# Transformer block with retention, differential attention and routed top-two experts

A Trainium2 kernel in raw Bass, and a series of changes to it. Each change is traced through the code, then its result is given.

The kernel modulates its input, projects it, runs retention and differential attention heads, mixes them into `x1`, and routes each token to two of 16 experts before a last normalization. Each engine has its own program, and semaphores with running counts order them; on the Vector engine `mark`, `link` and `wait_marks` count that engine's own steps in `dve_step`. Weight blocks pass through three `ring` buffers, which later hold expert weights together with `B` and half of `M`. In the expert stage the Pool engine gathers 128 token rows per tile into `xg`, the Tensor engine transposes and multiplies them, the Activation and Vector engines finish each step, and the result goes to `y_rows`. Finally the Pool engine gathers each token's two rows into `ygath` by `slot_i`, and they are weighted, added to `x1` and normalized.

## The inputs

The reference program's inputs, by name, type and shape:

~~~text
x: float32 [1, 1024, 1024]
c: float32 [1, 1024]
w_ada: float32 [1, 1024, 6144]
b_ada: float32 [1, 6144]
w_in: float32 [1, 1024, 3584]
w_out: float32 [1, 1024, 1024]
lambda_q1: float32 [1, 64]
lambda_k1: float32 [1, 64]
lambda_q2: float32 [1, 64]
lambda_k2: float32 [1, 64]
diff_subln: float32 [1, 128]
ln_mix_g: float32 [1, 1024]
ln_mix_b: float32 [1, 1024]
ln_ffn_g: float32 [1, 1024]
ln_ffn_b: float32 [1, 1024]
router_w: float32 [1024, 16]
router_b: float32 [16]
w_gate: float32 [1, 16, 1024, 512]
w_up: float32 [1, 16, 1024, 512]
w_down: float32 [1, 16, 512, 1024]
~~~

## The kernel

This version passes the check below. Parts that the changes do not touch are left out, as marked.

~~~python
import math
from contextlib import ExitStack
import concourse.bass as bass
from concourse import mybir
P = 128
D = 1024
S = 1024
NT = S // P
KC = D // P
H = 512
RET_H, DH = 8, 64
PAIRS = RET_H // 2
DIFF_H = 4
NE, NG, EPG = 16, 4, 4
DE = 512
FK = DE // P
MAX_TILES = (2 * S + NE * (P - 1)) // P
IDX_TILES = MAX_TILES + 1
assert IDX_TILES == 1 << 5 and P == 1 << 7
ALPHA = 2.0 ** 0.25
EPS = 1e-5
NEG = -1e30
BIG = 8192.0
LAMBDA_INIT = 0.8 - 0.6 * math.exp(0.0)
CONST_PARTS = [("ident", P), ("causal", P), ("neg_mask", P), ("before", P), ("cos", NT * 32), ("sin", NT * 32),
               ("v_decay", RET_H), ("q_decay", RET_H), ("chunk_decay", PAIRS), ("lower", EPG * EPG), ("steps", NT - 1)]
CONST_AT = {}
_at = 0
for _n, _w in CONST_PARTS:
    CONST_AT[_n] = (_at, _at + _w)
    _at += _w
CONST_W = _at
RING = 3
RQ, RK, RV, RG, DQ, DK, DV = range(7)
BLOCKS = [("ada", 0), ("ada", 1), ("ada", 2), ("ada", 3), ("in", RQ), ("in", RK), ("ada", 6), ("in", RV), ("ada", 7),
          ("in", RG), ("ada", 8), ("in", DV), ("ada", 9), ("in", DQ), ("ada", 4), ("in", DK), ("ada", 5), ("ada", 10),
          ("ada", 11), ("out", 0), ("out", 1)]
ADA_ORDER = [b for k, b in BLOCKS if k == "ada"]
PROJ_ORDER = [b for k, b in BLOCKS if k == "in"]
def slot_use(kind, b):
    n = BLOCKS.index((kind, b))
    return n % RING, n // RING + 1
def build(nc, x, c, w_ada, b_ada, w_in, w_out, lq1, lk1, lq2, lk2, subln, mix_g, mix_b, ffn_g, ffn_b, router_w,
          router_b, w_gate, w_up, w_down, consts, token_ids, out):
    f32, i32 = mybir.dt.float32, mybir.dt.int32
    ALU, ACT, AX = mybir.AluOpType, mybir.ActivationFunctionType, mybir.AxisListType
    z_rows = nc.dram_tensor("z_rows", (S, D), f32)
    slot_ids = nc.dram_tensor("slot_ids", (IDX_TILES * P, 1), i32)
    y_rows = nc.dram_tensor("y_rows", (MAX_TILES * P, D), f32)
# ... lines 50 to 54 left out
    with ExitStack() as ctx:
        def sb(name, shape, dt=f32):
            return ctx.enter_context(nc.sbuf_tensor(name, shape, dt))
        def sem(name):
            return ctx.enter_context(nc.semaphore(name))
        ring = [sb(f"ring{i}", [P, KC, H]) for i in range(RING)]
        A = sb("region_a", [P, 8192])
        B = sb("region_b", [P, 8192])
        C = sb("region_c", [P, 8192])
        M = sb("region_m", [P, 8192])
        V = sb("region_v", [P, 4096])
        cst = sb("cst", [P, CONST_W])
        ones = sb("ones", [P, P])
        g2b = sb("g2b", [P, D])
        b12 = sb("b12", [12, H])
        modcol = sb("modcol", [P, 4, KC])
# ... lines 71 to 73 left out
        def const(name):
            a, b = CONST_AT[name]
            return cst[:, a:b]
# ... lines 77 to 99 left out
        yb = C[:, 3584:4608]
        idx_all = C[:, 4608:4608 + IDX_TILES].bitcast(i32)
        idx_cur = C[:, 4672:4673].bitcast(i32)
        tok_i = C[:, 4680:4680 + NT].bitcast(i32)
# ... lines 104 to 118 left out
        def cols(a, n):
            return small[:, a:a + n]
# ... lines 121 to 143 left out
        psum = ctx.enter_context(nc.psum_tensor("psum", [P, 8, H], f32))
        def bank(i):
            return psum[:, i, :]
        def bank2(i):
            return psum[:, i:i + 2, :].rearrange("p b n -> p (b n)")
# ... lines 149 to 161 left out
        std_ready, xn_ready, turned, hT_act = (
            sem("std_ready"), sem("xn_ready"), sem("turned"), sem("hT_act"))
        hT_dve, proj_done, rot_ready, rotT_done = (
            sem("hT_dve"), sem("proj_done"), sem("rot_ready"), sem("rotT_done"))
        rotT_stored, rs_done, rp_ready, ro_done = (
            sem("rotT_stored"), sem("rs_done"), sem("rp_ready"), sem("ro_done"))
# ... lines 168 to 185 left out
        count_done, ids_zeroed, slots_ready, ids_out = (
            sem("count_done"), sem("ids_zeroed"), sem("slots_ready"), sem("ids_out"))
        ids_in, idx_ready, tok_in, idx_zero = (
            sem("ids_in"), sem("idx_ready"), sem("tok_in"), sem("idx_zero"))
        starts_ready, gathered, xgT_done, hg_stored = (
            sem("starts_ready"), sem("gathered"), sem("xgT_done"), sem("hg_stored"))
        gate_done, up_done, silu_done, he_ready = (
            sem("gate_done"), sem("up_done"), sem("silu_done"), sem("he_ready"))
        heT_done, heT_stored, y_done, y_stored = (
            sem("heT_done"), sem("heT_stored"), sem("y_done"), sem("y_stored"))
        y_out, yg_free, fvar, fstd = (
            sem("y_out"), sem("yg_free"), sem("fvar"), sem("fstd"))
        frstd, fn_ready, ffn_in, dve_step = (
            sem("frstd"), sem("fn_ready"), sem("ffn_in"), sem("dve_step"))
        pool_step = (
            sem("pool_step"))
        av_free = sem("av_free")
        y_zeroed = sem("y_zeroed")
        passed = sem("passed")
        x_in = [sem(f"x_in{i}") for i in range(NT)]
        proj_free = [sem(f"proj_free{i}") for i in range(2)]
        s_done = [sem(f"s_done{i}") for i in range(2)]
        exp_done = [sem(f"exp_done{i}") for i in range(2)]
        xr_in = [sem(f"xr_in{i}") for i in range(2)]
        z_out = [sem(f"z_out{i}") for i in range(2)]
        w_ready = [[sem(f"w_ready{q}{j}") for j in range(3)] for q in range(2)]
        y_in = [[sem(f"y_in{b}{j}") for j in range(2)] for b in range(2)]
        out_done = [sem(f"out_done{i}") for i in range(2)]
        block = ctx.enter_context(nc.Block())
        exp_w = [[ring[0][:], B[:, 0:4096].rearrange("p (k n) -> p k n", k=KC),
                  B[:, 4096:8192].rearrange("p (k n) -> p k n", k=FK)],
                 [ring[1][:], ring[2][:], M[:, 0:4096].rearrange("p (k n) -> p k n", k=FK)]]
        def bc(ap, shape, at):
            for d in at:
                ap = ap.unsqueeze(d)
            return ap.broadcast_to(shape)
        def keys(qb):
            return (qb + 1) * P
        def mod_bank(b):
            return bank(2 if b in (0, 1, 2, 3, 6, 7, 8, 9, 4) else 7)
        def used_up(kind, b):
            if kind == "ada":
                return mod_done, ADA_ORDER.index(b) + 1
            if kind == "in":
                return proj_done, NT * (PROJ_ORDER.index(b) + 1)
            return o_done, NT
        @block.sync
        def _(sp):
            for n, (kind, b) in enumerate(BLOCKS):
                s, _ = slot_use(kind, b)
                if n >= RING:
                    sp.wait_ge(*used_up(*BLOCKS[n - RING]))
                src = {"ada": w_ada_v, "in": w_in_v, "out": w_out_v}[kind][:, :, b * H:(b + 1) * H]
                sp.dma_start(ring[s][:], src).then_inc(slot_loaded[s], 16)
            def load_expert(e, q):
                gate = w_gate[0][bass.ds(e, 1)].rearrange("o (k p) n -> p (o k) n", p=P)
                up = w_up[0][bass.ds(e, 1)].rearrange("o (k p) n -> p (o k) n", p=P)
                down = w_down[0][bass.ds(e, 1)].rearrange("o (k p) n -> p (o k) n", p=P)
                for j, src in enumerate((gate, up, down)):
                    sp.dma_start(exp_w[q][j], src).then_inc(w_ready[q][j], 16)
            sp.wait_ge(mod_done, len(ADA_ORDER))
            sp.wait_ge(s_done[1], NT * DIFF_H)
            load_expert(0, 0)
            sp.wait_ge(o_done, NT)
            load_expert(1, 1)
            sp.wait_ge(starts_ready, 1)
            with sp.Fori(1, NE // 2) as i:
                for q in range(2):
                    end = sp.value_load(ts_i[0:1, bass.ds(i * 2 + (q - 1), 1)], min_val=1, max_val=MAX_TILES)
                    sp.wait_ge(y_done, end)
                    load_expert(i * 2 + q, q)
        @block.gpsimd
        def _(pool):
            pool.dma_start(craw, c.rearrange("o (p k) -> (o p) k", k=KC)).then_inc(small_in, 16)
            pool.dma_start(cst[:], consts).then_inc(consts_in, 16)
            pool.dma_start(b12[:], b_ada[0].rearrange("(b n) -> b n", n=H)).then_inc(small_in, 16)
            for i, v in enumerate((lq1, lk1, lq2, lk2)):
                pool.dma_start(lamv[:, i, :], v[0].partition_broadcast(P)).then_inc(small_in, 16)
            pool.dma_start(subg[:], subln[0].partition_broadcast(P)).then_inc(small_in, 16)
            pool.dma_start(rw[:], router_w.rearrange("(k p) e -> p k e", p=P)).then_inc(small_in, 16)
            pool.dma_start(router_bc[:], router_b.partition_broadcast(P)).then_inc(small_in, 16)
            pool.memset(g2b[:], 0.0).then_inc(pool_step, 1)
            pool.wait_ge(pool_step, 1)
            for g in range(NE, MAX_TILES):
                pool.dma_start(y_rows.ap()[g * P:(g + 1) * P, :], g2b[:]).then_inc(y_zeroed, 16)
            pool.wait_ge(av_done, NT * DIFF_H)
            pool.dma_start(ln_g, mix_g[0].partition_broadcast(P)).then_inc(ln_in, 16)
            pool.dma_start(ln_b, mix_b[0].partition_broadcast(P)).then_inc(ln_in, 16)
            pool.wait_ge(ln_in, 32)
            for t in range(NT):
                pool.wait_ge(un_ready, t + 1)
                pool.tensor_tensor(x1[:, t], u[:, t % 2], ln_g, ALU.mult).then_inc(pool_step, 1)
                pool.wait_ge(pool_step, t + 2)
                pool.tensor_tensor(x1[:, t], x1[:, t], ln_b, ALU.add).then_inc(x1_ready, 1)
            pool.wait_ge(x1_ready, NT)
            pool.memset(idx_all, 0).then_inc(idx_zero, 1)
            pool.wait_ge(idx_zero, 1)
            pool.dma_start(slot_ids.ap().rearrange("(p g) o -> p (g o)", p=P), idx_all).then_inc(ids_zeroed, 16)
            pool.dma_start(tok_i, token_ids).then_inc(tok_in, 16)
            pool.wait_ge(ids_zeroed, 16)
            pool.wait_ge(tok_in, 16)
            pool.wait_ge(slots_ready, 1)
            for t in range(NT):
                for j in range(2):
                    pool.indirect_dma_start(slot_ids.ap(), bass.IndirectOffsetOnAxis(ap=id_at[:, j, t:t + 1], axis=0),
                                            tok_i[:, t:t + 1], None).then_inc(ids_out, 16)
            pool.wait_ge(ids_out, 16 * 2 * NT)
            pool.dma_start(idx_all, slot_ids.ap().rearrange("(p g) o -> p (g o)", p=P)).then_inc(ids_in, 16)
            pool.wait_ge(ids_in, 16)
            pool.wait_ge(starts_ready, 1)
            total = pool.value_load(ts_i[0:1, NE:NE + 1], min_val=NE, max_val=MAX_TILES)
            with pool.Fori(0, total + 1) as g:
                pool.wait_ge(xgT_done, g)
                pool.tensor_copy(idx_cur, idx_all[:, bass.ds(g, 1)]).then_inc(idx_ready, 1)
                pool.wait_ge(idx_ready, g + 1)
                pool.sem_inc(passed, 1)
                pool.indirect_dma_start(xg, None, z_rows.ap(),
                                        bass.IndirectOffsetOnAxis(ap=idx_cur, axis=0)).then_inc(gathered, 16)
                pool.wait_ge(gathered, g * 16 + 16)
            pool.dma_start(ln_g, ffn_g[0].partition_broadcast(P)).then_inc(ffn_in, 16)
            pool.dma_start(ln_b, ffn_b[0].partition_broadcast(P)).then_inc(ffn_in, 16)
            pool.wait_ge(y_out, total * 16)
            pool.sem_inc(passed, 1)
            def final_affine(t):
                pool.wait_ge(fn_ready, t + 1)
                pool.tensor_tensor(fin[:, t % 2, 0], fin[:, t % 2, 0], ln_g, ALU.mult).then_inc(pool_step, 1)
                pool.wait_ge(pool_step, NT + 2 * t + 2)
                if t >= 2:
                    pool.wait_ge(out_done[t % 2], 16 * (t // 2))
                pool.tensor_tensor(fin[:, t % 2, 1], fin[:, t % 2, 0], ln_b, ALU.add).then_inc(pool_step, 1)
                pool.wait_ge(pool_step, NT + 2 * t + 3)
                pool.dma_start(out_v[:, t], fin[:, t % 2, 1]).then_inc(out_done[t % 2], 16)
            for t in range(NT):
                if t >= 2:
                    pool.wait_ge(yg_free, t - 1)
                for j in range(2):
                    pool.indirect_dma_start(ygath[:, t % 2, j], None, y_rows.ap(),
                                            bass.IndirectOffsetOnAxis(ap=slot_i[:, j, t:t + 1], axis=0)
                                            ).then_inc(y_in[t % 2][j], 16)
                if t == 0:
                    pool.wait_ge(ffn_in, 32)
                if t >= 1:
                    final_affine(t - 1)
            final_affine(NT - 1)
            for b in range(2):
                pool.wait_ge(out_done[b], 16 * NT // 2)
        @block.scalar
        def _(act):
# ... lines 334 to 355 left out
            def from_projection(g, dst, func=ACT.Copy, scale=1.0):
                act.wait_ge(proj_done, g + 1)
                nc.scalar.activation(dst, bank(g % 2), func, scale=scale).then_inc(proj_free[g % 2], 1)
# ... lines 359 to 367 left out
            def exps(i):
                for q in range(2):
                    act.wait_ge(max_ready, 2 * i + q + 1)
                    if i >= 2:
                        act.wait_ge(aT_done, i - 1)
                    nc.scalar.activation(probs[:, i % 2, q, 0:keys(i // DIFF_H)], bank2(2 * q)[:, 0:keys(i // DIFF_H)],
                                         ACT.Exp, bias=negmax[:, i % 2, q:q + 1], accum_out=zsum[:, i % 2, q:q + 1]
                                         ).then_inc(exp_done[q], 1)
# ... lines 376 to 402 left out
            def routed(t):
# ... lines 404 to 412 left out
                act.wait_ge(z_ready, t + 1)
                act.dma_start(z_rows.ap()[t * P:(t + 1) * P, :], z[:, b]).then_inc(z_out[b], 16)
                act.wait_ge(zT_done, t + 1)
                act.wait_ge(logits_done, t)
                for k in range(4):
                    last = nc.scalar.activation(h2T[:, k], bank(4)[:, k * P:(k + 1) * P], ACT.Identity,
                                                scale=modcol[:, 3, k:k + 1], bias=modcol[:, 2, k:k + 1])
                last.then_inc(h2_act, 1)
            for t in range(NT + 1):
                if t < NT:
                    mixed(t)
                if t >= 1:
                    routed(t - 1)
            act.wait_ge(lmax_ready, 1)
            nc.scalar.activation(r_exp, r_exp, ACT.Exp).then_inc(lexp_done, 1)
            act.wait_ge(starts_ready, 1)
            total = act.value_load(ts_i[0:1, NE:NE + 1], min_val=NE, max_val=MAX_TILES)
            def modulate_gathered():
                for k in range(KC):
                    last = nc.scalar.activation(hgT[:, k], bank2(2)[:, k * P:(k + 1) * P], ACT.Identity,
                                                scale=modcol[:, 3, k:k + 1], bias=modcol[:, 2, k:k + 1])
                last.then_inc(hg_stored, 1)
            act.wait_ge(xgT_done, 1)
            modulate_gathered()
            with act.Fori(0, total) as g:
                act.wait_ge(gate_done, g + 1)
                act.wait_ge(he_ready, g)
                nc.scalar.activation(sg, bank(0), ACT.Silu).then_inc(silu_done, 1)
                act.wait_ge(xgT_done, g + 2)
                modulate_gathered()
                act.wait_ge(y_stored, g + 1)
                act.dma_start(y_rows.ap()[bass.ds(g * P, P), :], yb).then_inc(y_out, 16)
            for t in range(NT):
                b = t % 2
                act.wait_ge(fvar, t + 1)
                nc.scalar.activation(l_std[:, b:b + 1], aggr[:, b, 1:2], ACT.Sqrt, bias=eps_c).then_inc(fstd, 1)
                act.wait_ge(frstd, t + 1)
                if t >= 2:
                    act.wait_ge(pool_step, NT + 2 * (t - 2) + 3)
                nc.scalar.activation(fin[:, b, 0], x1[:, t], ACT.Identity, scale=l_rstd[:, b:b + 1],
                                     bias=l_nb[:, b:b + 1]).then_inc(fn_ready, 1)
        @block.vector
        def _(dve):
            steps = [0]
            def link(ins):
                steps[0] += 1
                ins.then_inc(dve_step, 1)
                dve.wait_ge(dve_step, steps[0])
            def mark(ins):
                steps[0] += 1
                ins.then_inc(dve_step, 1)
            def wait_marks():
                dve.wait_ge(dve_step, steps[0])
            def statistics(src, st, ag, ready):
                mark(nc.vector.bn_stats(st[:, 0:6], src[:, 0:H]))
                mark(nc.vector.bn_stats(st[:, 6:12], src[:, H:D]))
                wait_marks()
                nc.vector.bn_aggr(ag, st.rearrange("p (s n) -> p s n", s=2)).then_inc(ready, 1)
            def invert(sd, ag, rs, nb, ready):
                link(nc.vector.reciprocal(rs, sd))
                nc.vector.tensor_scalar(nb, ag[:, 0:1], rs, -1.0, ALU.mult, ALU.mult).then_inc(ready, 1)
# ... lines 474 to 489 left out
            def ada_sum(b):
                s, uses = slot_use("ada", b)
                w = ring[s]
                dve.wait_ge(slot_loaded[s], 16 * uses)
                link(nc.vector.tensor_scalar(w[:, 0, :], w[:, 0, :], cond[:, 0:1], None, ALU.mult))
                for k in range(1, KC):
                    ins = nc.vector.scalar_tensor_tensor(out=w[:, 0, :], in0=w[:, k, :], scalar=cond[:, k:k + 1],
                                                         in1=w[:, 0, :], op0=ALU.mult, op1=ALU.add)
                    if k < KC - 1:
                        link(ins)
                ins.then_inc(ada_summed, 1)
            def mod_store(b):
                dve.wait_ge(mod_done, ADA_ORDER.index(b) + 1)
                vec, half = b // 2, b % 2
                if vec in (2, 5):
                    dst = (g1b if vec == 2 else g2b[:, :])[:, half * H:(half + 1) * H]
                    nc.vector.tensor_copy(dst, mod_bank(b)).then_inc(mod_stored, 1)
                else:
                    at, one = {0: (0, 0.0), 1: (1, 1.0), 3: (2, 0.0), 4: (3, 1.0)}[vec]
                    nc.vector.tensor_scalar(modcol[:, at, half * 4:half * 4 + 4], mod_bank(b)[:, 0:4], one, None,
                                            ALU.add).then_inc(mod_stored, 1)
# ... lines 511 to 521 left out
            dve.wait_ge(mod_stored, 4)
            for t in range(NT):
                dve.wait_ge(turned, 2 * t + 2)
                for k in range(4, KC):
                    last = nc.vector.tensor_scalar(hT[:, k, t * P:(t + 1) * P],
                                                   bank((2 * t + 1) % 4)[:, (k - 4) * P:(k - 3) * P],
                                                   modcol[:, 1, k:k + 1], modcol[:, 0, k:k + 1], ALU.mult, ALU.add)
                last.then_inc(hT_dve, 1)
            dve.wait_ge(consts_in, 16)
            for i in range(2 * NT):
                t = i % NT
                dve.wait_ge(proj_done, i + 1)
                v = bank(i % 2).rearrange("p (h a d) -> p h a d", h=RET_H, a=2)
                ta = t1.rearrange("p (h a d) -> p h a d", h=RET_H, a=2)
                tb = t2.rearrange("p (h a d) -> p h a d", h=RET_H, a=2)
                sin_b = bc(sin_t[:, t], [P, RET_H, 32], (1,))
                wait_marks()
                dve.wait_ge(rot_ready, i)
                mark(nc.vector.tensor_tensor(ta, v, bc(cos_t[:, t], [P, RET_H, 2, 32], (1, 1)), ALU.mult))
                mark(nc.vector.tensor_tensor(tb[:, :, 0], v[:, :, 1], sin_b, ALU.mult))
                nc.vector.tensor_tensor(tb[:, :, 1], v[:, :, 0], sin_b, ALU.mult).then_inc(proj_free[i % 2], 1)
                wait_marks()
                dve.wait_ge(proj_free[i % 2], i // 2 + 1)
                if 2 <= i < NT:
                    dve.wait_ge(rotT_done, i - 1)
                dst = (qrot[:, t % 2] if i < NT else rk[:, t]).rearrange("p (h a d) -> p h a d", h=RET_H, a=2)
                mark(nc.vector.tensor_tensor(dst[:, :, 0], ta[:, :, 0], tb[:, :, 0], ALU.subtract))
                nc.vector.tensor_tensor(dst[:, :, 1], ta[:, :, 1], tb[:, :, 1], ALU.add).then_inc(rot_ready, 1)
            ada_sum(6)
            for t in range(NT):
                g = 2 * NT + t
                dve.wait_ge(proj_done, g + 1)
                nc.vector.tensor_tensor(vs[:, t].rearrange("p (h d) -> p h d", h=RET_H),
                                        bank(g % 2).rearrange("p (h d) -> p h d", h=RET_H),
                                        bc(const("v_decay"), [P, RET_H, DH], (2,)), ALU.mult
                                        ).then_inc(proj_free[g % 2], 1)
                if t == 4:
                    mod_store(6)
            ada_sum(7)
            mod_store(7)
            ada_sum(8)
            q_dec = const("q_decay").rearrange("p (c r) -> p c r", r=2)
            dve.wait_ge(rot_ready, 2 * NT)
            for n in range(NT):
                dve.wait_ge(rs_done, n + 1)
                dve.wait_ge(ro_done, n)
                mark(nc.vector.tensor_tensor(pm[:, 0], bank(3).rearrange("p (c n) -> p c n", c=PAIRS),
                                             bc(const("causal"), [P, PAIRS, P], (1,)), ALU.mult))
                nc.vector.tensor_tensor(pm[:, 1], bank(4).rearrange("p (c n) -> p c n", c=PAIRS),
                                        bc(const("causal"), [P, PAIRS, P], (1,)), ALU.mult).then_inc(rp_ready, 1)
                if n == 4:
                    mod_store(8)
                dve.wait_ge(ro_done, n + 1)
                o = t1.rearrange("p (c r d) -> p c r d", c=PAIRS, r=2)
                oh = t1.rearrange("p (h d) -> p h d", h=RET_H)
                xc = t2.rearrange("p (h d) -> p h d", h=RET_H)
                sq = qrot[:, 0].rearrange("p (h d) -> p h d", h=RET_H)
                wait_marks()
                for r in range(2):
                    ins = nc.vector.tensor_tensor(o[:, :, r], bank(5 + r)[:, 0:PAIRS * DH].rearrange("p (c d) -> p c d", c=PAIRS),
                                                  bc(q_dec[:, :, r], [P, PAIRS, DH], (2,)), ALU.mult)
                    if r == 0:
                        mark(ins)
                ins.then_inc(ro_free, 1)
                if n < NT - 1:
                    dve.wait_ge(kv_done, n + 1)
                    kv = bank(7).rearrange("p (c n) -> p c n", c=PAIRS)
                    mark(nc.vector.tensor_tensor(state_new[0:DH], kv[0:DH, :, 0:DH], state[0:DH], ALU.add))
                    mark(nc.vector.tensor_tensor(state_new[DH:P], kv[DH:P, :, DH:P], state[DH:P], ALU.add))
                    wait_marks()
                    nc.vector.tensor_tensor(state, state_new, bc(const("chunk_decay"), [P, PAIRS, DH], (2,)), ALU.mult
                                            ).then_inc(state_ready, 1)
                    dve.wait_ge(state_ready, n + 1)
                wait_marks()
                dve.wait_ge(ro_free, n + 1)
                link(nc.vector.tensor_reduce(hsum, oh, AX.X, ALU.add))
                link(nc.vector.tensor_scalar(hsum, hsum, 1.0 / DH, None, ALU.mult))
                link(nc.vector.tensor_tensor(xc, oh, bc(hsum, [P, RET_H, DH], (2,)), ALU.subtract))
                link(nc.vector.tensor_tensor(sq, xc, xc, ALU.mult))
                nc.vector.tensor_reduce(hvar, sq, AX.X, ALU.add).then_inc(rvar_ready, 1)
                dve.wait_ge(rstd_ready, n + 1)
                link(nc.vector.reciprocal(hstd, hstd))
                link(nc.vector.tensor_tensor(xc, xc, bc(hstd, [P, RET_H, DH], (2,)), ALU.mult))
                if n == 0:
                    dve.wait_ge(proj_free[0], 4 * NT // 2)
                    dve.wait_ge(proj_free[1], 4 * NT // 2)
                mark(nc.vector.tensor_tensor(ret_out[:, n], t2, ret_out[:, n], ALU.mult))
            for b in (9, 4, 5, 10):
                ada_sum(b)
                if b == 10:
                    dve.wait_ge(y_zeroed, 16 * (MAX_TILES - NE))
                mod_store(b)
            def maxima(i):
                for q in range(2):
                    dve.wait_ge(s_done[q], i + 1)
                    nc.vector.tensor_reduce(negmax[:, i % 2, q:q + 1], bank2(2 * q)[:, 0:keys(i // DIFF_H)], AX.X, ALU.max,
                                            negate=True).then_inc(max_ready, 1)
            def combine(i):
                b, qb, h = i % 2, i // DIFF_H, i % DIFF_H
                dve.wait_ge(exp_done[0], i + 1)
                dve.wait_ge(exp_done[1], i + 1)
                link(nc.vector.reciprocal(zinv[:, b], zsum[:, b]))
                mark(nc.vector.tensor_copy(r1[:, qb % 2, h:h + 1], zinv[:, b, 0:1]))
                link(nc.vector.scalar_tensor_tensor(out=zinv[:, b, 1:2], in0=zinv[:, b, 1:2], scalar=zsum[:, b, 0:1],
                                                    in1=nlam, op0=ALU.mult, op1=ALU.mult))
                nc.vector.scalar_tensor_tensor(out=probs[:, b, 0, 0:keys(qb)], in0=probs[:, b, 1, 0:keys(qb)],
                                               scalar=zinv[:, b, 1:2], in1=probs[:, b, 0, 0:keys(qb)],
                                               op0=ALU.mult, op1=ALU.add).then_inc(a_ready, 1)
            def heads_out(qb):
                dve.wait_ge(av_done, DIFF_H * (qb + 1))
                o = dif_out[:, qb].rearrange("p (h e) -> p h e", h=DIFF_H)
                nc.vector.tensor_tensor(o, bank(6).rearrange("p (h e) -> p h e", h=DIFF_H),
                                        bc(r1[:, qb % 2], [P, DIFF_H, P], (2,)), ALU.mult).then_inc(av_free, 1)
                dve.wait_ge(av_free, qb + 1)
                link(nc.vector.tensor_tensor(sqt.rearrange("p (h e) -> p h e", h=DIFF_H), o, o, ALU.mult))
                nc.vector.tensor_reduce(ssq[:, qb * DIFF_H:(qb + 1) * DIFF_H], sqt.rearrange("p (h e) -> p h e", h=DIFF_H),
                                        AX.X, ALU.add).then_inc(ssq_ready, 1)
            maxima(0)
            for i in range(NT * DIFF_H):
                if i + 1 < NT * DIFF_H:
                    maxima(i + 1)
                combine(i)
                if i % DIFF_H == 0 and i > 0:
                    heads_out(i // DIFF_H - 1)
                if i == 5:
# ... lines 647 to 652 left out
            def mix(t):
                o = dif_out[:, t].rearrange("p (h e) -> p h e", h=DIFF_H)
                link(nc.vector.tensor_tensor(o, o, bc(ssq[:, t * DIFF_H:(t + 1) * DIFF_H], [P, DIFF_H, P], (2,)), ALU.mult))
                nc.vector.tensor_tensor(o, o, bc(subg[:], [P, DIFF_H, P], (1,)), ALU.mult).then_inc(mix_ready, 1)
# ... lines 657 to 669 left out
            def routed(t):
                b = t % 2
                dve.wait_ge(x1_ready, t + 1)
                statistics(x1[:, t], z_stat[:, b], z_aggr[:, b], zvar)
                dve.wait_ge(zstd, t + 1)
                invert(z_std[:, b:b + 1], z_aggr[:, b], z_rstd[:, b:b + 1], z_nb[:, b:b + 1], zrstd)
                dve.wait_ge(zT_done, t + 1)
                dve.wait_ge(logits_done, t)
                for k in range(4, KC):
                    last = nc.vector.tensor_scalar(h2T[:, k], bank(5)[:, (k - 4) * P:(k - 3) * P],
                                                   modcol[:, 3, k:k + 1], modcol[:, 2, k:k + 1], ALU.mult, ALU.add)
                last.then_inc(h2_dve, 1)
# ... lines 682 to 699 left out
            def ranks(values, n, gt, ge, rank):
                v = values.rearrange("p (g e) -> p g e", e=EPG)
                g4 = gt.rearrange("p (g e j) -> p g e j", e=EPG, j=EPG)
                q4 = ge.rearrange("p (g e j) -> p g e j", e=EPG, j=EPG)
                vj, ve = bc(v, [P, n, EPG, EPG], (2,)), bc(v, [P, n, EPG, EPG], (3,))
                mark(nc.vector.tensor_tensor(g4, vj, ve, ALU.is_gt))
                link(nc.vector.tensor_tensor(q4, vj, ve, ALU.is_equal))
                link(nc.vector.tensor_tensor(q4, q4, bc(lower, [P, n, EPG, EPG], (1,)), ALU.mult))
                link(nc.vector.tensor_tensor(g4, g4, q4, ALU.add))
                link(nc.vector.tensor_reduce(rank, g4, AX.X, ALU.add))
# ... lines 710 to 740 left out
            link(nc.vector.tensor_reduce(r_hi, te(r_tmp), AX.X, ALU.max))
            link(nc.vector.tensor_tensor(te(r_tot), te(r_tmp), bc(r_hi, [P, NT, NE], (2,)), ALU.is_equal))
            link(nc.vector.tensor_tensor(te(r_gt[:, 0:NT * NE]), te(r_tot), te(r_prob), ALU.mult))
            link(nc.vector.tensor_reduce(gates[:, 1], te(r_gt[:, 0:NT * NE]), AX.X, ALU.add))
            link(nc.vector.tensor_tensor(r_tot, r_mask, r_tot, ALU.subtract))
            link(nc.vector.tensor_tensor(te(r_gt[:, 0:NT * NE]), te(r_tot), te(r_prob), ALU.mult))
            link(nc.vector.tensor_reduce(gates[:, 0], te(r_gt[:, 0:NT * NE]), AX.X, ALU.add))
            link(nc.vector.tensor_tensor(r_tot, r_tot, r_tmp, ALU.mult))
            link(nc.vector.tensor_reduce(r_lo, te(r_tot), AX.X, ALU.add))
            link(nc.vector.tensor_copy(slot_i[:, 0], r_lo))
            link(nc.vector.tensor_copy(slot_i[:, 1], r_hi))
            link(nc.vector.tensor_single_scalar(id_at[:], slot_i[:], 7, ALU.logical_shift_right))
            link(nc.vector.tensor_scalar(id_low, slot_i[:], P - 1, 5, ALU.bitwise_and, ALU.logical_shift_left))
            nc.vector.tensor_tensor(id_at[:], id_at[:], id_low, ALU.bitwise_or).then_inc(slots_ready, 1)
            dve.wait_ge(starts_ready, 1)
            total = dve.value_load(ts_i[0:1, NE:NE + 1], min_val=NE, max_val=MAX_TILES)
            with dve.Fori(0, total) as g:
                dve.wait_ge(silu_done, g + 1)
                dve.wait_ge(up_done, g + 1)
                dve.wait_ge(heT_done, g)
                nc.vector.tensor_tensor(he, sg, bank(1), ALU.mult).then_inc(he_ready, 1)
                dve.wait_ge(heT_done, g + 1)
                dve.wait_ge(y_done, g)
                nc.vector.tensor_copy(heT, bank(4).rearrange("p (k n) -> p k n", k=FK)).then_inc(heT_stored, 1)
                dve.wait_ge(y_done, g + 1)
                dve.wait_ge(y_out, g * 16)
                nc.vector.tensor_tensor(yb, bank2(5), g2b[:], ALU.mult).then_inc(y_stored, 1)
            def last_norm(t):
                b = t % 2
                dve.wait_ge(fstd, t + 1)
                invert(l_std[:, b:b + 1], aggr[:, b], l_rstd[:, b:b + 1], l_nb[:, b:b + 1], frstd)
            for t in range(NT):
                b = t % 2
                dve.wait_ge(y_in[b][0], 16 * (t // 2 + 1))
                dve.wait_ge(y_in[b][1], 16 * (t // 2 + 1))
                link(nc.vector.tensor_scalar(ygath[:, b, 1], ygath[:, b, 1], gates[:, 1, t:t + 1], None, ALU.mult))
                link(nc.vector.scalar_tensor_tensor(out=ygath[:, b, 1], in0=ygath[:, b, 0], scalar=gates[:, 0, t:t + 1],
                                                    in1=ygath[:, b, 1], op0=ALU.mult, op1=ALU.add))
                nc.vector.scalar_tensor_tensor(out=x1[:, t], in0=x1[:, t], scalar=ALPHA, in1=ygath[:, b, 1],
                                               op0=ALU.mult, op1=ALU.add).then_inc(yg_free, 1)
                dve.wait_ge(yg_free, t + 1)
                statistics(x1[:, t], stat[:, b], aggr[:, b], fvar)
# ... lines 783 to 786 left out
        def _(pe):
# ... lines 788 to 836 left out
            def turn_rotated(i):
                pe.wait_ge(rot_ready, i + 1)
                if i >= 2:
                    pe.wait_ge(rotT_stored, i - 1)
                src = qrot[:, i % 2] if i < NT else rk[:, i - NT]
                for p in range(PAIRS):
                    last = tr(bank(3 + i % 2)[:, p * P:(p + 1) * P], src[:, p * P:(p + 1) * P], ident)
                last.then_inc(rotT_done, 1)
# ... lines 845 to 949 left out
            def routed(t):
                pe.wait_ge(z_ready, t + 1)
                pe.wait_ge(h2_act, t)
                pe.wait_ge(h2_dve, t)
                for k in range(KC):
                    last = tr(bank(4 + k // 4)[:, (k % 4) * P:(k % 4 + 1) * P], z[:, t % 2, k * P:(k + 1) * P], ident)
                last.then_inc(zT_done, 1)
                pe.wait_ge(h2_act, t + 1)
                pe.wait_ge(h2_dve, t + 1)
                for k in range(KC):
                    last = mm(bank(7)[:, t * NE:(t + 1) * NE], h2T[:, k], rw[:, k], start=(k == 0), stop=(k == KC - 1))
                last.then_inc(logits_done, 1)
# ... lines 962 to 965 left out
                if t < NT:
                    mixed(t)
                if t >= 1:
                    routed(t - 1)
            pe.wait_ge(mask_ready, 1)
            mm(bank(0)[:, 0:NT * NE], const("before"), r_mask, start=True, stop=True)
            mm(bank(1)[:, 0:NT * NE], ones[:], r_mask, start=True, stop=True).then_inc(count_done, 1)
            def turn_gathered(done):
                pe.wait_ge(gathered, done * 16 + 16)
                pe.wait_ge(hg_stored, done)
                for k in range(KC):
                    last = tr(bank2(2)[:, k * P:(k + 1) * P], xg[:, k * P:(k + 1) * P], ident)
                last.then_inc(xgT_done, 1)
            pe.wait_ge(slots_ready, 1)
            pe.wait_ge(o_free, NT)
            pe.wait_ge(av_free, NT)
            turn_gathered(0)
            with pe.Fori(0, NE // 2) as i:
                for q in range(2):
                    first = pe.value_load(ts_i[0:1, bass.ds(i * 2 + q, 1)], min_val=0, max_val=MAX_TILES)
                    end = pe.value_load(ts_i[0:1, bass.ds(i * 2 + (q + 1), 1)], min_val=1, max_val=MAX_TILES)
                    for j in range(3):
                        pe.wait_ge(w_ready[q][j], i * 16 + 16)
                    pe.sem_inc(passed, 1)
                    w_g, w_u, w_d = exp_w[q]
                    with pe.Fori(first, end) as g:
                        pe.wait_ge(hg_stored, g + 1)
                        pe.wait_ge(silu_done, g)
                        for k in range(KC):
                            last = mm(bank(0), hgT[:, k], w_g[:, k, :], start=(k == 0), stop=(k == KC - 1))
                        last.then_inc(gate_done, 1)
                        pe.wait_ge(he_ready, g)
                        for k in range(KC):
                            last = mm(bank(1), hgT[:, k], w_u[:, k, :], start=(k == 0), stop=(k == KC - 1))
                        last.then_inc(up_done, 1)
                        turn_gathered(g + 1)
                        pe.wait_ge(he_ready, g + 1)
                        pe.wait_ge(heT_stored, g)
                        for k in range(FK):
                            last = tr(bank(4)[:, k * P:(k + 1) * P], he[:, k * P:(k + 1) * P], ident)
                        last.then_inc(heT_done, 1)
                        pe.wait_ge(heT_stored, g + 1)
                        pe.wait_ge(y_stored, g)
                        for half in range(2):
                            for k in range(FK):
                                last = mm(bank(5 + half), heT[:, k], w_d[:, k, half * H:(half + 1) * H],
                                          start=(k == 0), stop=(k == FK - 1))
                        last.then_inc(y_done, 1)
def table_of_constants():
    import numpy as np
    p = np.arange(P)
    inv = (np.float32(1.0) / np.float32(10000.0) ** (np.arange(0, DH, 2, dtype=np.float32) / np.float32(DH))).astype(np.float32)
    angle = (np.arange(S, dtype=np.float32)[:, None] * inv[None, :]).astype(np.float32).astype(np.float64)
    gamma = 1.0 - 2.0 ** (-5.0 - np.arange(RET_H))
    by_tile = lambda a: a.reshape(NT, P, 32).transpose(1, 0, 2).reshape(P, NT * 32)
    pair_head = 2 * np.arange(PAIRS)[None, :] + (p // DH)[:, None]
    parts = {
        "ident": np.eye(P),
        "causal": p[:, None] <= p[None, :],
# ... lines 1025 to 1031 left out
        "lower": np.tile((np.arange(EPG)[None, :] < np.arange(EPG)[:, None]).reshape(1, -1), (P, 1)),
        "steps": np.tile(P * np.arange(1, NT)[None, :], (P, 1)),
    }
    return np.ascontiguousarray(np.concatenate([np.asarray(parts[n], np.float32) for n, _ in CONST_PARTS], axis=1))
_INS = ["x", "c", "w_ada", "b_ada", "w_in", "w_out", "lambda_q1", "lambda_k1", "lambda_q2", "lambda_k2", "diff_subln",
        "ln_mix_g", "ln_mix_b", "ln_ffn_g", "ln_ffn_b", "router_w", "router_b", "w_gate", "w_up", "w_down"]
def kernel(**inputs):
# ... lines 1039 to 1045 left out
    for name in _INS + ["consts", "token_ids"]:
        a = np.ascontiguousarray(inputs[name] if name in inputs else tables[name])
        arrays[f"in_{name}"] = a
        args.append(nc.dram_tensor(f"in_{name}", a.shape, mybir.dt.from_np(a.dtype), kind="ExternalInput").ap())
    out = nc.dram_tensor("out", (1, S, D), mybir.dt.float32, kind="ExternalOutput").ap()
# ... lines 1051 to 1054 left out
~~~

## The check

Each version is built for the chip and then run in the instruction-level simulator with its race detector on. The run must end, and the outputs must be finite and agree with the reference within bounds. A version can fail by a data race (a PSUM bank conflict among them), a semaphore race, a deadlock, NaN or inf, wrong values, a read of memory that it has not written, or a refusal by the build. The simulator fills memory that was never written with NaN and refuses most reads of bytes that still belong to an earlier tile.

## Change 1, to the kernel above

~~~diff
--- before.py
+++ after.py
@@ -16,7 +16,6 @@
 FK = DE // P
 MAX_TILES = (2 * S + NE * (P - 1)) // P
 IDX_TILES = MAX_TILES + 1
-assert IDX_TILES == 1 << 5 and P == 1 << 7
 ALPHA = 2.0 ** 0.25
 EPS = 1e-5
 NEG = -1e30
@@ -200,8 +199,6 @@
         pool_step = (
             sem("pool_step"))
         av_free = sem("av_free")
-        y_zeroed = sem("y_zeroed")
-        passed = sem("passed")
         x_in = [sem(f"x_in{i}") for i in range(NT)]
         proj_free = [sem(f"proj_free{i}") for i in range(2)]
         s_done = [sem(f"s_done{i}") for i in range(2)]
@@ -264,10 +261,6 @@
             pool.dma_start(subg[:], subln[0].partition_broadcast(P)).then_inc(small_in, 16)
             pool.dma_start(rw[:], router_w.rearrange("(k p) e -> p k e", p=P)).then_inc(small_in, 16)
             pool.dma_start(router_bc[:], router_b.partition_broadcast(P)).then_inc(small_in, 16)
-            pool.memset(g2b[:], 0.0).then_inc(pool_step, 1)
-            pool.wait_ge(pool_step, 1)
-            for g in range(NE, MAX_TILES):
-                pool.dma_start(y_rows.ap()[g * P:(g + 1) * P, :], g2b[:]).then_inc(y_zeroed, 16)
             pool.wait_ge(av_done, NT * DIFF_H)
             pool.dma_start(ln_g, mix_g[0].partition_broadcast(P)).then_inc(ln_in, 16)
             pool.dma_start(ln_b, mix_b[0].partition_broadcast(P)).then_inc(ln_in, 16)
@@ -275,7 +268,7 @@
             for t in range(NT):
                 pool.wait_ge(un_ready, t + 1)
                 pool.tensor_tensor(x1[:, t], u[:, t % 2], ln_g, ALU.mult).then_inc(pool_step, 1)
-                pool.wait_ge(pool_step, t + 2)
+                pool.wait_ge(pool_step, t + 1)
                 pool.tensor_tensor(x1[:, t], x1[:, t], ln_b, ALU.add).then_inc(x1_ready, 1)
             pool.wait_ge(x1_ready, NT)
             pool.memset(idx_all, 0).then_inc(idx_zero, 1)
@@ -298,22 +291,21 @@
                 pool.wait_ge(xgT_done, g)
                 pool.tensor_copy(idx_cur, idx_all[:, bass.ds(g, 1)]).then_inc(idx_ready, 1)
                 pool.wait_ge(idx_ready, g + 1)
-                pool.sem_inc(passed, 1)
+                pool.wait_ge(ids_in, 16)
                 pool.indirect_dma_start(xg, None, z_rows.ap(),
                                         bass.IndirectOffsetOnAxis(ap=idx_cur, axis=0)).then_inc(gathered, 16)
                 pool.wait_ge(gathered, g * 16 + 16)
             pool.dma_start(ln_g, ffn_g[0].partition_broadcast(P)).then_inc(ffn_in, 16)
             pool.dma_start(ln_b, ffn_b[0].partition_broadcast(P)).then_inc(ffn_in, 16)
             pool.wait_ge(y_out, total * 16)
-            pool.sem_inc(passed, 1)
             def final_affine(t):
                 pool.wait_ge(fn_ready, t + 1)
                 pool.tensor_tensor(fin[:, t % 2, 0], fin[:, t % 2, 0], ln_g, ALU.mult).then_inc(pool_step, 1)
-                pool.wait_ge(pool_step, NT + 2 * t + 2)
+                pool.wait_ge(pool_step, NT + 2 * t + 1)
                 if t >= 2:
                     pool.wait_ge(out_done[t % 2], 16 * (t // 2))
                 pool.tensor_tensor(fin[:, t % 2, 1], fin[:, t % 2, 0], ln_b, ALU.add).then_inc(pool_step, 1)
-                pool.wait_ge(pool_step, NT + 2 * t + 3)
+                pool.wait_ge(pool_step, NT + 2 * t + 2)
                 pool.dma_start(out_v[:, t], fin[:, t % 2, 1]).then_inc(out_done[t % 2], 16)
             for t in range(NT):
                 if t >= 2:
@@ -448,7 +440,7 @@
                 nc.scalar.activation(l_std[:, b:b + 1], aggr[:, b, 1:2], ACT.Sqrt, bias=eps_c).then_inc(fstd, 1)
                 act.wait_ge(frstd, t + 1)
                 if t >= 2:
-                    act.wait_ge(pool_step, NT + 2 * (t - 2) + 3)
+                    act.wait_ge(pool_step, NT + 2 * (t - 2) + 2)
                 nc.scalar.activation(fin[:, b, 0], x1[:, t], ACT.Identity, scale=l_rstd[:, b:b + 1],
                                      bias=l_nb[:, b:b + 1]).then_inc(fn_ready, 1)
         @block.vector
@@ -608,8 +600,6 @@
                 mark(nc.vector.tensor_tensor(ret_out[:, n], t2, ret_out[:, n], ALU.mult))
             for b in (9, 4, 5, 10):
                 ada_sum(b)
-                if b == 10:
-                    dve.wait_ge(y_zeroed, 16 * (MAX_TILES - NE))
                 mod_store(b)
             def maxima(i):
                 for q in range(2):
@@ -986,7 +976,7 @@
                     end = pe.value_load(ts_i[0:1, bass.ds(i * 2 + (q + 1), 1)], min_val=1, max_val=MAX_TILES)
                     for j in range(3):
                         pe.wait_ge(w_ready[q][j], i * 16 + 16)
-                    pe.sem_inc(passed, 1)
+                    pe.wait_ge(starts_ready, 1)
                     w_g, w_u, w_d = exp_w[q]
                     with pe.Fori(first, end) as g:
                         pe.wait_ge(hg_stored, g + 1)
~~~

The change removes the zero fill of `y_rows` with its semaphore and an assert, renumbers the `pool_step` waits, and puts waits on `ids_in` and `starts_ready` at two of the three places where `passed` was incremented. Two things are to be checked: whether every `y_rows` row gathered into `ygath` is written by the expert loop first, and whether each new `pool_step` threshold equals the count of increments it must cover.

`act.dma_start(y_rows.ap()[bass.ds(g * P, P), :], yb)` runs for `g` from 0 to `total - 1`, stores 128 rows each time and adds 16 to `y_out`. `pool.wait_ge(y_out, total * 16)` stands ahead of the gathers. Slot s lies in tile s >> 7, as `id_at` is formed, and `total`, entry 16 of `ts_i`, ends the last expert's tiles. Padding slots keep the 0 of `pool.memset(idx_all, 0)`, so their rows are computed too. Every gathered row has been stored.

Without the memset's increment, multiply `t` of the `x1` loop brings `pool_step` to t + 1, eight in all, which is the new wait. In `final_affine(t)` the multiply brings it to 8 + 2t + 1 and the add to 8 + 2t + 2, the two new thresholds. The Activation engine rewrites `fin[:, b, 0]` behind 8 + 2(t - 2) + 2, the count of the add that read it two steps earlier.

The wait on `ids_in` repeats one passed before the loop. `starts_ready` is 1 before the first gather, which `turn_gathered(0)` awaits, so neither added wait can hold.

Verdict: it passes the check.

Result: the version passed the check.

## Change 2, to the kernel above

~~~diff
--- before.py
+++ after.py
@@ -252,7 +252,7 @@
             with sp.Fori(1, NE // 2) as i:
                 for q in range(2):
                     end = sp.value_load(ts_i[0:1, bass.ds(i * 2 + (q - 1), 1)], min_val=1, max_val=MAX_TILES)
-                    sp.wait_ge(y_done, end)
+                    sp.wait_ge(y_done, end + 1)
                     load_expert(i * 2 + q, q)
         @block.gpsimd
         def _(pool):
~~~

The change makes the sync engine wait for one more `y_done` increment before it loads a later expert's weights over an earlier expert's. Two things are to be checked: whether every expert owns at least one tile, so that `y_done` passes `end` without the load being held, and whether the tile that supplies the extra increment uses only weights that earlier `load_expert` calls have brought in.

`total` is loaded with `min_val=NE`, 16 tiles for 16 experts. The constants "steps" are `P * np.arange(1, NT)`, 128 to 896 with no 0, so they count tiles beyond a first one, and an expert without tokens still owns a tile. For the expert e = 2i + q to be loaded, `end` is entry e - 1 of `ts_i`: the end of expert e - 2 and the `first` of expert e - 1. The Tensor engine adds 1 to `y_done` per tile, so `end + 1` is reached by the first tile of expert e - 1. The largest request, at e = 15, is met by expert 14.

Expert e - 1 uses the other set, `exp_w[1 - q]`. Its load stands earlier in the sync engine's program: `load_expert(1, 1)` for e = 2, and after that the preceding turn of the `q` loop. For e above 2 that load in turn waited for the first tile of expert e - 2; `load_expert(1, 1)` waits for no tile. Each wait rests on an earlier expert, so no circle forms, and the higher threshold still covers the last tile that read the set being overwritten.

Verdict: it passes the check.

Result: the version passed the check.

## Change 3, on top of change 2

~~~diff
--- before.py
+++ after.py
@@ -295,7 +295,7 @@
             pool.wait_ge(starts_ready, 1)
             total = pool.value_load(ts_i[0:1, NE:NE + 1], min_val=NE, max_val=MAX_TILES)
             with pool.Fori(0, total + 1) as g:
-                pool.wait_ge(xgT_done, g)
+                pool.wait_ge(xgT_done, g + 1)
                 pool.tensor_copy(idx_cur, idx_all[:, bass.ds(g, 1)]).then_inc(idx_ready, 1)
                 pool.wait_ge(idx_ready, g + 1)
                 pool.sem_inc(passed, 1)
@@ -304,7 +304,7 @@
                 pool.wait_ge(gathered, g * 16 + 16)
             pool.dma_start(ln_g, ffn_g[0].partition_broadcast(P)).then_inc(ffn_in, 16)
             pool.dma_start(ln_b, ffn_b[0].partition_broadcast(P)).then_inc(ffn_in, 16)
-            pool.wait_ge(y_out, total * 16)
+            pool.wait_ge(y_out, total * 16 + 16)
             pool.sem_inc(passed, 1)
             def final_affine(t):
                 pool.wait_ge(fn_ready, t + 1)
@@ -436,11 +436,11 @@
             modulate_gathered()
             with act.Fori(0, total) as g:
                 act.wait_ge(gate_done, g + 1)
-                act.wait_ge(he_ready, g)
+                act.wait_ge(he_ready, g + 1)
                 nc.scalar.activation(sg, bank(0), ACT.Silu).then_inc(silu_done, 1)
-                act.wait_ge(xgT_done, g + 2)
+                act.wait_ge(xgT_done, g + 3)
                 modulate_gathered()
-                act.wait_ge(y_stored, g + 1)
+                act.wait_ge(y_stored, g + 2)
                 act.dma_start(y_rows.ap()[bass.ds(g * P, P), :], yb).then_inc(y_out, 16)
             for t in range(NT):
                 b = t % 2
@@ -754,16 +754,18 @@
             nc.vector.tensor_tensor(id_at[:], id_at[:], id_low, ALU.bitwise_or).then_inc(slots_ready, 1)
             dve.wait_ge(starts_ready, 1)
             total = dve.value_load(ts_i[0:1, NE:NE + 1], min_val=NE, max_val=MAX_TILES)
+            for buffer_free in (he_ready, heT_stored, y_stored):
+                dve.sem_inc(buffer_free, 1)
             with dve.Fori(0, total) as g:
-                dve.wait_ge(silu_done, g + 1)
+                dve.wait_ge(silu_done, g + 2)
                 dve.wait_ge(up_done, g + 1)
-                dve.wait_ge(heT_done, g)
+                dve.wait_ge(heT_done, g + 1)
                 nc.vector.tensor_tensor(he, sg, bank(1), ALU.mult).then_inc(he_ready, 1)
-                dve.wait_ge(heT_done, g + 1)
-                dve.wait_ge(y_done, g)
+                dve.wait_ge(heT_done, g + 2)
+                dve.wait_ge(y_done, g + 1)
                 nc.vector.tensor_copy(heT, bank(4).rearrange("p (k n) -> p k n", k=FK)).then_inc(heT_stored, 1)
-                dve.wait_ge(y_done, g + 1)
-                dve.wait_ge(y_out, g * 16)
+                dve.wait_ge(y_done, g + 2)
+                dve.wait_ge(y_out, g * 16 + 16)
                 nc.vector.tensor_tensor(yb, bank2(5), g2b[:], ALU.mult).then_inc(y_stored, 1)
             def last_norm(t):
                 b = t % 2
@@ -979,6 +981,8 @@
             pe.wait_ge(slots_ready, 1)
             pe.wait_ge(o_free, NT)
             pe.wait_ge(av_free, NT)
+            for buffer_free in (xgT_done, heT_done, y_done):
+                pe.sem_inc(buffer_free, 1)
             turn_gathered(0)
             with pe.Fori(0, NE // 2) as i:
                 for q in range(2):
@@ -990,22 +994,22 @@
                     w_g, w_u, w_d = exp_w[q]
                     with pe.Fori(first, end) as g:
                         pe.wait_ge(hg_stored, g + 1)
-                        pe.wait_ge(silu_done, g)
+                        pe.wait_ge(silu_done, g + 1)
                         for k in range(KC):
                             last = mm(bank(0), hgT[:, k], w_g[:, k, :], start=(k == 0), stop=(k == KC - 1))
                         last.then_inc(gate_done, 1)
-                        pe.wait_ge(he_ready, g)
+                        pe.wait_ge(he_ready, g + 1)
                         for k in range(KC):
                             last = mm(bank(1), hgT[:, k], w_u[:, k, :], start=(k == 0), stop=(k == KC - 1))
                         last.then_inc(up_done, 1)
                         turn_gathered(g + 1)
-                        pe.wait_ge(he_ready, g + 1)
-                        pe.wait_ge(heT_stored, g)
+                        pe.wait_ge(he_ready, g + 2)
+                        pe.wait_ge(heT_stored, g + 1)
                         for k in range(FK):
                             last = tr(bank(4)[:, k * P:(k + 1) * P], he[:, k * P:(k + 1) * P], ident)
                         last.then_inc(heT_done, 1)
-                        pe.wait_ge(heT_stored, g + 1)
-                        pe.wait_ge(y_stored, g)
+                        pe.wait_ge(heT_stored, g + 2)
+                        pe.wait_ge(y_stored, g + 1)
                         for half in range(2):
                             for k in range(FK):
                                 last = mm(bank(5 + half), heT[:, k], w_d[:, k, half * H:(half + 1) * H],
~~~

The change raises most thresholds of the expert pipeline by one step and has the Vector and Tensor engines pre-increment six of its semaphores. Two things are to be checked: whether the first `modulate_gathered()`, behind `act.wait_ge(xgT_done, 1)`, runs only after `turn_gathered(0)`, and whether `silu_done` and `y_out` can reach the values that the first pass waits for.

`pe.sem_inc(buffer_free, 1)` raises `xgT_done` to 1 ahead of `turn_gathered(0)`, whose transposes bring it to 2. The wait before the first `modulate_gathered()` is still `act.wait_ge(xgT_done, 1)`, so the increment alone opens it. The Activation engine then reads `bank2(2)`, banks 2 and 3, while the Tensor engine waits for 16 on `gathered`. In `turn_gathered(0)` the wait on `hg_stored` asks for 0, and the transposes go on to write bank 2. No semaphore orders that write against the read, on the same bank and partitions. The Trainium skill's PSUM page states that the hardware does not arbitrate such a pair; the read also takes data from before the transposes.

There are further faults. `silu_done` must be 1 before the first gate matmuls, yet the Silu that adds to it waits for their `gate_done`. The Vector engine wants 16 on `y_out` before the first `yb`, while the store that adds it waits for that `yb`. Both circles lie behind `turn_gathered(0)` and the first modulation, so the bank race is met first.

Verdict: it fails with a data race.

Result: the version failed with a data race.

~~~text
PsumBankConflict: PSUM bank conflict (core 0): PE WRITE(psum) and the earlier Activation READ(psum) both use PSUM bank 2, partitions 0-31, and nothing orders them: the earlier instruction is Activation instruction #296 and engine PE is only synchronized with Activation instructions through #292. Two engines may not access one 2048-byte PSUM bank within the same 32-partition quadrant at the same time, reads included and whether or not their bytes overlap (here partitions 0-127 on Activation and 0-127 on PE): the bank is one single-ported RAM per partition and the hardware does not arbitrate. On trn2 the NEFF runs to completion and NRT reports TRAINIUM_NC_ERROR_TYPE_PSUM_COLLISION (NRT_EXEC_COMPLETED_WITH_ERR, code 1004), a colliding read can return corrupted data and a colliding Activation or DVE write is mostly dropped; measured for every pairing of a PE write, an Activation read or write and a DVE read or write in one block, clean across quadrants and across banks. Order the two with a semaphore wait, or put them on different banks. (neuron-cc's scheduler fences such pairs, in a pass concourse does not run; Tile serializes the accesses to each PSUM bank.)
[cut]
~~~

## Change 4, to the kernel above

~~~diff
--- before.py
+++ after.py
@@ -979,6 +979,8 @@
             pe.wait_ge(slots_ready, 1)
             pe.wait_ge(o_free, NT)
             pe.wait_ge(av_free, NT)
+            for buffer_free in (xgT_done, heT_done, y_done):
+                pe.sem_inc(buffer_free, 1)
             turn_gathered(0)
             with pe.Fori(0, NE // 2) as i:
                 for q in range(2):
~~~

The change has the Tensor engine increment `xgT_done`, `heT_done` and `y_done` once each before `turn_gathered(0)`, with every wait on them kept as it was. Two things are to be checked: whether the gather into `xg` still waits until the previous tile's transposes have read it, and whether the copies from `bank(4)` and `bank2(5)` still wait for the matmul work that fills them.

Gather `g` must follow the transposes of tile g - 1, and `pool.wait_ge(xgT_done, g)` counted exactly those. The count now runs one ahead, so gather 1 may overwrite `xg` before `turn_gathered(0)` has read it.

At g = 0 the waits for `heT_done` and `y_done` at g + 1 are met by the increments alone. The copies may read `bank(4)` and `bank2(5)` before tile 0 fills them.

The sync engine also counts `y_done`. For i = 1, q = 0, `sp.wait_ge(y_done, end)` uses entry 1 of `ts_i`, the tile count of expert 0, and then loads expert 2's gate weights over `ring[0]`. It now passes one tile early. With a one-tile expert 0 the increment alone opens it, before the Tensor engine has passed its wait on `w_ready[0][j]` behind `turn_gathered(0)`. Expert 0's own gate load is then not known to have landed, and the Trainium skill's DMA page states that sharing a queue does not order two DMAs. Both write `ring[0]` unordered. This comes first: gather 1 and the transposes of `turn_gathered(0)`, which `act.wait_ge(xgT_done, 1)` no longer places before the first modulation, stand behind gather 0, and the copies behind tile 0's matmuls.

Verdict: it fails with a data race.

Result: the version failed with a data race.

~~~text
RaceCondition: Single-core race (core 0)
WRITE(ring0) without proper synchronization with prior op WRITE(ring0) that updates w_ready00 to 16, but this WRITE only waited on w_ready00 >= 0. Both are SDMA packets (numbered per (queue, engine) ring, over the whole run, in the order their producers registered them): prior is packets on HWDGE queue of SP (qSPDynamicHW) engines 0,1,2,3,4,5,6,7,8,9,10,11,12,13,14,15 (#21 on engine 0); current is packets on HWDGE queue of SP (qSPDynamicHW) engines 0,1,2,3,4,5,6,7,8,9,10,11,12,13,14,15 (#27 on engine 0): same ring (engine 0), but no packet from #21 up to (not including) #27 carries DMB or WB,  [cut]
[cut]
~~~

## Change 5, on top of change 1

~~~diff
--- before.py
+++ after.py
@@ -16,6 +16,7 @@
 FK = DE // P
 MAX_TILES = (2 * S + NE * (P - 1)) // P
 IDX_TILES = MAX_TILES + 1
+assert IDX_TILES == 1 << 5 and P == 1 << 7
 ALPHA = 2.0 ** 0.25
 EPS = 1e-5
 NEG = -1e30
@@ -291,7 +292,6 @@
                 pool.wait_ge(xgT_done, g)
                 pool.tensor_copy(idx_cur, idx_all[:, bass.ds(g, 1)]).then_inc(idx_ready, 1)
                 pool.wait_ge(idx_ready, g + 1)
-                pool.wait_ge(ids_in, 16)
                 pool.indirect_dma_start(xg, None, z_rows.ap(),
                                         bass.IndirectOffsetOnAxis(ap=idx_cur, axis=0)).then_inc(gathered, 16)
                 pool.wait_ge(gathered, g * 16 + 16)
@@ -553,7 +553,6 @@
             mod_store(7)
             ada_sum(8)
             q_dec = const("q_decay").rearrange("p (c r) -> p c r", r=2)
-            dve.wait_ge(rot_ready, 2 * NT)
             for n in range(NT):
                 dve.wait_ge(rs_done, n + 1)
                 dve.wait_ge(ro_done, n)
@@ -568,7 +567,6 @@
                 oh = t1.rearrange("p (h d) -> p h d", h=RET_H)
                 xc = t2.rearrange("p (h d) -> p h d", h=RET_H)
                 sq = qrot[:, 0].rearrange("p (h d) -> p h d", h=RET_H)
-                wait_marks()
                 for r in range(2):
                     ins = nc.vector.tensor_tensor(o[:, :, r], bank(5 + r)[:, 0:PAIRS * DH].rearrange("p (c d) -> p c d", c=PAIRS),
                                                   bc(q_dec[:, :, r], [P, PAIRS, DH], (2,)), ALU.mult)
@@ -976,7 +974,6 @@
                     end = pe.value_load(ts_i[0:1, bass.ds(i * 2 + (q + 1), 1)], min_val=1, max_val=MAX_TILES)
                     for j in range(3):
                         pe.wait_ge(w_ready[q][j], i * 16 + 16)
-                    pe.wait_ge(starts_ready, 1)
                     w_g, w_u, w_d = exp_w[q]
                     with pe.Fori(first, end) as g:
                         pe.wait_ge(hg_stored, g + 1)
~~~

The change restores the assert and removes the in-loop `ids_in` and `starts_ready` waits, as well as the `rot_ready` wait and `wait_marks()` ahead of the retention writes. Two things are to be checked: whether all earlier reads of `t1` are over when a retention step writes it through `o`, and whether remaining waits order the `idx_all` and `ts_i` writes before their readers.

The last rotation step reads `t1` in a marked subtract and in an add that raises `rot_ready`. `ada_sum(6)` follows at once, then 7 and 8, with seven `link` calls each. `steps[0]` is a running total, so the first link already waits for the subtract's mark. The add is ahead of that linked op in the queue; the Trainium skill's PSUM page calls the Vector engine's queue strict FIFO, so once the linked op has completed the add in front of it has read its inputs. Inside the retention loop both readers of `oh`, the reduce into `hsum` and the subtract into `xc`, are links, complete before the next step writes `o`. Every read of `t1` is over in time.

`pool.wait_ge(ids_in, 16)` still stands between the load of `idx_all` and the gather loop, which only reads it. On the Tensor engine the deleted wait stood behind both loads of `ts_i`. Those follow `turn_gathered(0)`, which needs 16 on `gathered`, and the Pool engine issues that gather behind `pool.wait_ge(starts_ready, 1)`. The restored assert holds: `IDX_TILES` is 32 and `P` is 128.

Verdict: it passes the check.

Result: the version passed the check.
